# A change to a kernel

A Trainium2 kernel in raw Bass. Each change is traced through the code before it is run; then its result is given, and at the end why.

## The inputs

From the reference program:

~~~python
D_MODEL = 2048
BATCH = 1
SEQ = 256
DEPTH = 1
HEAD_DIM = 128
BRANCH_W = D_MODEL // 2
N_BRANCH = 3
NSA_HEADS = BRANCH_W // HEAD_DIM
NSA_KV_HEADS = NSA_HEADS // 4
NSA_GROUP = NSA_HEADS // NSA_KV_HEADS
CMP_BLOCK = 32
CMP_STRIDE = 16
SEL_BLOCK = 64
SEL_TOPK = 16
WINDOW = 512
Q_BLOCK = 128
SEL_QCHUNK = 16
SB_HEADS = BRANCH_W // HEAD_DIM
HG_DK = 128
HG_DV = 128
HG_HEADS = BRANCH_W // HG_DV
HG_CHUNK = 64
D_FF = 256 * ((8 * D_MODEL // 3 + 255) // 256)
CONV_W = 3
REL_BUCKETS = 32
REL_MAX_DIST = 128
EPS = 1e-6
NEG = -1e30
TINY = 1e-30
NSA_Q = NSA_HEADS * HEAD_DIM
NSA_KV = NSA_KV_HEADS * HEAD_DIM
NSA_GATE = 3 * NSA_HEADS
SB_W = SB_HEADS * HEAD_DIM
HG_KW = HG_HEADS * HG_DK
HG_VW = HG_HEADS * HG_DV
SPLIT_SIZES = (NSA_Q,) + (NSA_KV,) * 6 + (NSA_GATE,) + (SB_W,) * 3 + (HG_KW, HG_KW, HG_VW, HG_VW, N_BRANCH * D_MODEL)
IN_COLS = sum(SPLIT_SIZES)
N_HEADS = 4
BRANCH_WIDTH = N_HEADS * HEAD_DIM
N_BRANCHES = 4
DIFF_DIM = HEAD_DIM // 2
IDX_HEADS = 16
def setup_inputs(seed=0):
    out = dict(first_inputs(seed))
    for name, value in second_inputs(seed + 1).items():
        if name != "x":
            out[name + "_2"] = value
    return out
def setup_inputs(seed=0):
    import zlib
    import numpy as np
    out = dict(_drawn_inputs(seed))
    spreads = {}
    factors = {'norm_attn': 3.96,
     'nsa_q_gain': 8.0,
     'nsa_k_gain': 8.0,
     'cmp_pos': 8.0,
     'rel_bias': 7.347,
     'hg_norm_gain': 8.0,
     'norm_ffn': 4.158,
     'conv_b': 4.206,
     'diff_lq1_2': 64.0,
     'diff_lk1_2': 6.183,
     'diff_lq2_2': 42.048,
     'diff_lk2_2': 31.096,
     'diff_subln_w_2': 42.788,
     'norm_w_2': 3.713,
     'fox_b_f_2': 8.0}
    for name, (base, spread) in spreads.items():
        noise = np.random.default_rng([zlib.crc32(name.encode()), seed]).standard_normal(out[name].shape)
        drawn = base * np.exp(spread * noise) if base else spread * noise
        out[name] = jnp.asarray(drawn.astype(out[name].dtype))
    for name, factor in factors.items():
        out[name] = (out[name] * factor).astype(out[name].dtype)
    return out
~~~

## The kernel

This version passes the check below. Parts that the changes do not touch are left out, as marked.

~~~python
from contextlib import ExitStack
import math
import concourse.bass as bass
import numpy as np
from concourse import mybir
F32 = mybir.dt.float32
F32R = mybir.dt.float32r
I32 = mybir.dt.int32
ALU = mybir.AluOpType
ACT = mybir.ActivationFunctionType
AX = mybir.AxisListType.X
T = 256
P = 128
D = 2048
KT = D // P
HEADS = 8
# ... lines 17 to 19 left out
FT = FF // P
# ... lines 21 to 29 left out
SCALE = float(P) ** -0.5
# ... lines 31 to 37 stand in the diff
N_SB = 24
N_SB1 = 8
N_HG = 32
N_CW = 4
N_G = 16
N_Y = 8
N_O = 16
N_UP = 2 * FT
N_DN = FT
N_B = 57
N_Z = 16
N_Y2 = 4
B_SB = N_NSA
B_CW = B_SB + N_SB1
B_SB2 = B_CW + N_CW
B_HG = B_SB2 + N_SB - N_SB1
B_G = B_HG + N_HG
B_G0 = B_G + 2 * N_G
B_Y = B_G0 + N_G
B_O = B_Y + 3 * N_Y
B_UP = B_O + N_O
B_DN = B_UP + N_UP
B_B = B_DN + N_DN
# ... lines 61 to 65 left out
def use(n):
    if n <= B_CW:
        return n
    if n <= B_DN:
        return n - N_CW
    return n - N_CW - N_DN - max(0, min(n - B_Y2, 4 * N_Y2))
# ... lines 72 to 85 left out
N_BROW = HEADS + 3 * HEADS2 + 1
R_DSA, R_DIFF, R_DIL, R_FOX = HEADS, HEADS + 4, HEADS + 8, HEADS + 12
ROWW = 512
PITCH = ROWW + 1
BK = 66
def build(nc, wstream, xT_d, const_d, vec_d, tab_d, hot_d, out):
    bias_d = nc.dram_tensor("bias_scratch", (N_BROW, P, PITCH), F32, kind="Internal").ap()
# ... lines 93 to 95 left out
    with ExitStack() as ctx:
# ... lines 97 to 105 left out
        def at(name, shape, offset, dt=F32):
# ... lines 107 to 117 left out
        A = at("arena", [P, 92, T], o_ar)
        SCR = at("scratch", [P, KT * T], o_ar + 76 * TILE)
        XT = at("XT", [P, KT, T], o_ar + 76 * TILE)
        GL = at("GL", [P, KT * T], o_hl)
# ... lines 122 to 124 left out
        brow = A[:, 74:76, :].rearrange("p a b -> p (a b)")
# ... lines 126 to 147 left out
        gates = small("gates", T)
# ... lines 149 to 155 left out
        fsig = [gates, vc]
# ... lines 157 to 160 left out
        gring = [[SCR[:, 3072 + i * T:3072 + (i + 1) * T] for i in range(4)],
                 [A[:, 56, :], A[:, 57, :], gates[:, :], vc[:, :]]]
        assert top[0] <= nc.sbuf_usable_end, (top[0], nc.sbuf_usable_end)
        sqsum, sqt = gates, vc
# ... lines 165 to 167 left out
        gps = [ctx.enter_context(nc.psum_tensor(f"gemm{i}", [P, 512], F32)) for i in range(2)]
        M = ctx.enter_context(nc.psum_tensor("mix", [P, 6, 512], F32))
        sums = [M[:, b, 0:T] for b in (5, 5, 0, 5)]
        def early_bank(r, j):
            return gps[(use((0, B_UP, B_B)[r]) + j) % 2][:, :] if j < 2 or j > 5 else M[:, j - 1, :]
        def halves(bank):
            return bank.rearrange("p (c t) -> p t c", c=2)
        names = """gains_in ones_in const_in tab_in bias_rows bias_evac bias_out
            sq_ready sq_sum acc_ready xg_ready xg_h xg_l f_taps hp_ready rstd_ready ss_ready ln_ready fin_out hh_ready h_ready
            hi_ready lo_ready gemm_done evac_done
            act_step dve_step g0_sig
            nsa_sq nsa_ss nsa_rstd nsa_qk blk_f blk_h blk_l gelu_a gelu_b gelu_ready gelu_t gelu_c
            cmp2 cmp_sq cmp_ss cmp_rstd cmp_ready vt_ready vt_done gt_ready gexp gate_ready
# ... lines 181 to 196 left out
        class Step:
            def __init__(self, eng, sem):
                self.eng, self.sem, self.n, self.it, self.per = eng, sem, 0, 0, 0
            def mark(self, ins):
                ins.then_inc(self.sem, 1)
                self.n += 1
                return ins
            def hold(self):
                self.eng.wait_ge(self.sem, self.n + self.it * self.per)
            def link(self, ins):
                self.mark(ins)
                self.hold()
        def blocks(eng, n0, count, body, step=None, per=0):
            loops = count // RING
            if loops > 1:
                with eng.Fori(0, loops) as it:
                    if step:
                        step.it, step.per = it, per * RING
                        began = step.n
# ... lines 216 to 248 left out
        def _(sp):
# ... lines 250 to 254 left out
            def spill(layer, first, u0):
                def body(n, slot, turn, i, j):
                    reload(n, slot, turn, i, j)
                    sp.wait_ge(s["evac_done"], i + (u0 + 1))
# ... lines 259 to 270 left out
            blocks(sp, 0, B_G, reload)
            blocks(sp, B_G, 2 * N_G, spill(0, 0, use(B_G)))
            blocks(sp, B_G0, B_G2 - B_G0, reload)
            blocks(sp, B_G2, 4 * N_G, spill(1, 2 * N_G, use(B_G2)))
# ... lines 275 to 281 left out
        def _(pool):
# ... lines 283 to 293 stand in the diff
                pool.dma_start(btile[i % 2][:, 0:T], flat[:, 127:127 + T]).then_inc(bias_in[i % 2], 16)
# ... lines 295 to 304 left out
            for h in range(HEADS):
# ... lines 306 to 313 stand in the diff
                beside(B_Y + 2 + k)
                gates_back(0, GL[:, :], k)
            for k in range(4):
                beside(B_Y + N_Y + k)
                if k == 0:
                    pool.wait_ge(s["evac_done"], use(B_Y + N_Y))
# ... lines 320 to 323 left out
            for k in range(4):
                pool.wait_ge(s["evac_done"], use(B_O + 4 * k + 4))
                pool.dma_start(x1_d[:, quarter(k), :], XT1[:, quarter(k), :]).then_inc(s["x_saved"], 16)
            pool.wait_ge(s["x_saved"], 64)
            for k in range(4):
                beside(B_DN + k)
# ... lines 330 to 336 stand in the diff
                pool.wait_ge(s["xd_done"], done)
# ... lines 338 to 340 left out
            for k in range(3 * HEADS2):
# ... lines 342 to 344 left out
                elif k == 1:
                    pool.wait_ge(s["evac_done"], use(B_Z))
# ... lines 347 to 364 left out
        def _(pe):
# ... lines 366 to 369 left out
            def mm2(bank, w, mh, mx, slot, first, last):
                def high():
                    return pe.matmul(bank.rearrange("p (c t) -> p c t", c=2), whi[slot][:, w], mx, start=first, stop=last)
                def low():
                    return pe.matmul(bank[:, 0:T], wlo[slot][:, w], mh, start=False, stop=False)
# ... lines 375 to 381 left out
            def project(n0, count, mh, ml, kt=KT, fresh=None):
                u0 = use(n0)
                def body(n, slot, turn, i, j):
                    pe.wait_ge(s["lo_ready"], n + 1)
                    u, bank = u0 + i, (u0 + j) % 2
                    if not (isinstance(u, int) and u < 2):
                        pe.wait_ge(s["evac_done"], u - 1)
                    for c in range(BT // kt):
                        for k in range(kt):
                            if fresh and k % fresh[2] == 0:
                                pe.wait_ge(fresh[0], fresh[1] + k // fresh[2] + 1)
                            if kt == KT:
                                ins = mm2(gps[bank][:, :], cols(k), mh(k), ml(k), slot, k == 0, k == KT - 1)
                            else:
                                ins = mm3(gps[bank][:, c * T:(c + 1) * T], cols(c * kt + k),
                                          mh(k), ml(k), slot, k == 0, k == kt - 1)
                    ins.then_inc(s["gemm_done"], 1)
                blocks(pe, n0, count, body)
            def pair(n0, sem, marks, mh, mx, between=None):
                u0, k0 = use(n0), 0
                pe.wait_ge(s["evac_done"], u0 - 1)
                for count, k1 in marks:
                    pe.wait_ge(sem, count)
                    for b in range(2):
                        if k0 == 0:
                            pe.wait_ge(s["lo_ready"], n0 + b + 1)
                            pe.wait_ge(s["evac_done"], u0 + b - 1)
# ... lines 409 to 415 left out
            def hk(k):
                return HH[:, k, :]
            def xk(k):
                return HX[:, k::KT, :]
            def ux(r, k):
                return UX[r][:, k::U_STEP[r], :]
            at = [0]
            def advance(count, fresh=None):
                project(at[0], count, hk, xk, fresh=fresh)
                at[0] += count
            def norm_sums(r):
                bank = sums[r]
                if r != 0:
                    pe.wait_ge(s["acc_ready"], r)
                    ins = pe.matmul(bank, ones, sqsum[:, :], start=True, stop=r != 2)
                if r in (0, 2):
                    pe.wait_ge(s["ones_in"], 16)
                    pe.wait_ge(s["sq_sum"], 4 if r == 0 else 7)
                    ins = pe.matmul(bank, ones, SQ[r][:, 0, :], start=r == 0, stop=True)
                ins.then_inc(s["ss_ready"], 1)
            def early(r, n0, began, count):
                for j in range(began, began + count):
                    n = n0 + j
                    pe.wait_ge(s["lo_ready"], n + 1)
                    if j > 5:
                        pe.wait_ge(s["evac_done"], use(n0) + j - 5)
                    for k in range(KT):
                        if r == 0 and j == 0 and k % 4 == 0:
                            pe.wait_ge(s["xg_l"], k // 4 + 1)
                        ins = mm2(early_bank(r, j), cols(k), UH[r][:, k, :], ux(r, k), n % RING, k == 0, k == KT - 1)
                    ins.then_inc(s["gemm_done"], 1)
            def turn(ps, src, n=P, p0=0):
                return pe.transpose(ps, src, ident[p0:p0 + n, p0:p0 + n])
            early(0, 0, 0, 3)
# ... lines 450 to 457 stand in the diff
# ... lines 458 to 462 left out
            advance(N_SB1 - 2)
            pe.wait_ge(s["blk_l"], 2)
            for b in range(N_CW):
# ... lines 466 to 468 left out
                for i in range(BT):
# ... lines 470 to 472 left out
# ... lines 473 to 486 stand in the diff
                ins = turn(M[:, 5, j * 30:j * 30 + 30], SCR[0:30, 768 + j * P:768 + (j + 1) * P], 30)
# ... lines 488 to 516 left out
            for h in range(HEADS):
# ... lines 518 to 526 left out
                turn(M[0:N_CMP, 5, SEG:512], sc[:, 0:15]).then_inc(s["nsa_pt"], 1)
# ... lines 528 to 537 left out
            pe.wait_ge(s["nsa_out"], HEADS)
# ... lines 539 to 573 left out
            pe.wait_ge(s["evac_done"], use(B_G))
            pe.wait_ge(s["sb_out"], HEADS)
# ... lines 576 to 604 left out
            for h in range(HEADS):
# ... lines 606 to 616 left out
            for n in range(3):
                pe.wait_ge(s["o_l"], n + 1)
                n0 = B_Y + n * N_Y
                project(n0, N_Y, lambda k: OH[n % 2][:, k, :], lambda k: OL[n % 2][:, k, :], 8)
            pair(B_O, s["mg_l"], [(i + 1, 2 * i + 2) for i in range(N_Y)], hk, xk)
# ... lines 622 to 630 stand in the diff
                if half:
                    pe.wait_ge(s["evac_done"], use(B_DN))
# ... lines 633 to 642 left out
                n0 = B_DN + half * (N_DN // 2)
                down(n0, n0 % RING, 0, 0, 0, first=True)
                blocks(pe, n0 + 1, N_DN // 2 - 2, lambda n, slot, t_, i, j: down(n, slot, t_, i + 1, j))
                n1 = n0 + N_DN // 2 - 1
                pe.wait_ge(s["f_lo"], FT)
# ... lines 648 to 658 stand in the diff
            for r in range(2):
                for i in range(8):
                    v = (8, 20, 32, 44)[2 * r + i // 4] + i % 4
                    for t in range(2):
                        ins = turn(M[:, i // 2, (i % 2) * T + t * P:(i % 2) * T + t * P + P], A[:, v, t * P:t * P + P])
# ... lines 664 to 666 left out
            for t in range(2):
                ins = turn(M[:, 4, t * 32:t * 32 + 20], A[64:84, 56, t * P:t * P + P], 20, 64)
# ... lines 669 to 714 left out
            for i in range(4 * HEADS2):
# ... lines 716 to 722 left out
                turn(M[:, 2, T:SEG], e[:, P:T]).then_inc(s["at_pt"], 1)
# ... lines 724 to 755 left out
        def _(act):
            me = Step(act, s["act_step"])
            f = act.activation
            def split(n, slot, turn):
                act.wait_ge(raw_in[slot], (turn + 1) * 16)
# ... lines 761 to 775 left out
            def to_scratch(began):
                def take(n, bank, i, j, it):
                    c = i + began
                    act.wait_ge(s["evac_done"], c + (use(B_G0) + 1))
# ... lines 780 to 782 left out
            stages = ((0, B_G0, lambda i: None), (B_G0, B_Y, to_scratch), (B_B, B_Y2, lambda i: None))
            at = [0]
            def advance(count):
                while count:
                    first, end, take = [x for x in stages if x[0] <= at[0] < x[1]][0]
                    n = min(count, end - at[0])
                    plain(at[0], n, take(at[0] - first))
                    at[0] += n
                    count -= n
# ... lines 792 to 795 left out
            def high(r, k):
                act.wait_ge(s["hp_ready"], 4 * r + k + 1)
                c = slice(4 * k, 4 * k + 4)
                f(HH[:, c, :], NM[r][:, c, :], ACT.Copy).then_inc(s["hh_ready"], 1)
            def early_high(r, count, c):
# ... lines 801 to 807 stand in the diff
                    if r == 0 and j == 0:
                        act.wait_ge(s["bias_rows"], 1)
# ... lines 810 to 818 stand in the diff
                act.wait_ge(x_in[k], 16)
# ... lines 820 to 824 left out
                    split(0, 0, 0)
# ... lines 826 to 839 stand in the diff
            f(SCR[:, 0:3072], SCR[:, 0:3072], ACT.Exp, scale=-0.5).then_inc(s["nsa_rstd"], 1)
            advance(2)
# ... lines 842 to 848 stand in the diff
            f(x2, x, ACT.Square).then_inc(s["gelu_a"], 1)
            act.wait_ge(s["vt_ready"], 1)
            f(tiles(14, 16), M[:, 2, :], ACT.Copy)
            f(tiles(18, 20), M[:, 3, :], ACT.Copy).then_inc(s["vt_done"], 1)
            act.wait_ge(s["gt_ready"], 1)
# ... lines 854 to 861 left out
            me.link(f(kc[:, 0:30], M[:, 1, 0:30], ACT.Copy))
# ... lines 863 to 871 left out
            def nsa_exps(h):
                act.wait_ge(s["nsa_max"], h + 1)
                seg = [SE[:, 0:T], SE[:, SEG:SEG + T], SE[:, T:SEG], SE[:, SEG + T:768], sc[:, 0:15], sc[:, 16:23]]
                for i, e in enumerate(seg):
# ... lines 876 to 878 left out
            for h in range(HEADS):
# ... lines 880 to 884 left out
                if h + 1 < HEADS:
                    nsa_exps(h + 1)
# ... lines 887 to 893 stand in the diff
            def logs(h):
# ... lines 895 to 898 left out
                me.link(f(ln, M[:, b, 0:SEG], ACT.Abs))
                me.link(f(ln, ln, ACT.Exp, scale=-1.0))
# ... lines 901 to 903 left out
            for h in range(HEADS):
# ... lines 905 to 907 left out
                if h + 1 < HEADS:
# ... lines 909 to 914 left out
            act.wait_ge(s["evac_done"], use(B_G))
            act.wait_ge(s["sb_out"], HEADS)
# ... lines 917 to 953 left out
            me.hold()
# ... lines 955 to 962 left out
            def gate(n, g, chunks):
                for k in chunks:
                    act.wait_ge(gate_in[n % 3], 64 * (n // 3) + 16 * (k + 1))
                    f(g[:, k * 1024:(k + 1) * 1024], g[:, k * 1024:(k + 1) * 1024], ACT.Sigmoid).then_inc(s["g_sig"], 1)
# ... lines 967 to 969 left out
# ... lines 970 to 975 stand in the diff
            operand(2)
            for i in range(N_Y):
                plain(B_Y + N_Y + i, 1)
                if i % 2 == 0:
                    gate(0, GL, (i // 2,))
            for i in range(N_Y):
                if i < N_Y - 1:
                    plain(B_Y + 2 * N_Y + i, 1)
                if i % 2 == 0:
                    gate(1, SCR, (i // 2,))
# ... lines 986 to 989 left out
            def xg_high(n, bank, i, j, it):
# ... lines 991 to 995 left out
            def conv(n, bank, i, j):
                act.wait_ge(s["evac_done"], i + (use(B_UP) + 1))
# ... lines 998 to 1018 left out
# ... lines 1019 to 1033 stand in the diff
            hi(FT - 1, (FT - 1) % 2)
# ... lines 1035 to 1043 left out
            early_high(2, 4 + KT + 3, slice(8, 12))
# ... lines 1045 to 1052 stand in the diff
                    v = (8, 20, 32, 44)[2 * r + i]
# ... lines 1054 to 1064 left out
            me.link(f(lsf[:, 8:16], lsf[:, 0:8], ACT.Abs))
            me.link(f(lsf[:, 8:16], lsf[:, 8:16], ACT.Exp, scale=-1.0))
# ... lines 1067 to 1097 left out
            act.wait_ge(s["evac_done"], use(B_G2))
# ... lines 1099 to 1111 left out
            gate(2, tiles(0, 16), (0, 1))
            advance(1)
            gate(2, tiles(0, 16), (2, 3))
            advance(1)
# ... lines 1116 to 1124 stand in the diff
            plain(B_O2 - 1, 1)
# ... lines 1126 to 1128 left out
        def _(dve):
            me = Step(dve, s["dve_step"])
            tt, ts, stt = dve.tensor_tensor, dve.tensor_scalar, dve.scalar_tensor_tensor
            def split(n, slot, turn):
                dve.wait_ge(s["hi_ready"], n + 1)
                tt(wlo[slot][:, :], raw[slot][:, :], whi[slot][:, :].bitcast(F32), ALU.subtract).then_inc(s["lo_ready"], 1)
            def ahead(n, slot, turn):
# ... lines 1136 to 1138 left out
                split(n + AHEAD, s2 % RING, turn + s2 // RING)
            loop = [0]
            def plain(n0, count, u0=0, take=None, per=0):
                def body(n, slot, turn, i, j):
# ... lines 1143 to 1153 left out
            def to_arena(dst0):
                def take(n, u0, i, j):
                    dve.wait_ge(s["gemm_done"], n + 1)
                    join(tile(i + dst0), gps[(u0 + j) % 2][:, :]).then_inc(s["evac_done"], 1)
                return take
            def to_gates(n, u0, i, j):
                dve.wait_ge(s["gemm_done"], n + 1)
                join(gates[:, :], gps[(u0 + j) % 2][:, :]).then_inc(s["evac_done"], 1)
            def to_ring(layer, began):
                def take(n, u0, i, j):
# ... lines 1164 to 1170 left out
                    join(gring[layer][r], gps[(u0 + j) % 2][:, :]).then_inc(s["evac_done"], 1)
                return take
            def to_scratch(began):
                def take(n, u0, i, j):
# ... lines 1175 to 1179 left out
                    join(d, gps[(u0 + j) % 2][:, :]).then_inc(s["evac_done"], 1)
# ... lines 1181 to 1186 left out
            def advance(count):
                while count:
                    first, end, take = [x for x in stages if x[0] <= at[0] < x[1]][0]
                    n = min(count, end - at[0])
                    plain(at[0], n, use(at[0]), take(at[0] - first))
                    at[0] += n
                    count -= n
            def factor(r):
                dve.wait_ge(s["ln_ready"], r + 1)
                dve.reciprocal(rstd[:, :], rstd[:, :]).then_inc(s["rstd_ready"], 1)
# ... lines 1197 to 1201 left out
            def normed(r, k, sem):
                c = slice(4 * k, 4 * k + 4)
                tt(NM[r][:, c, :], XG[r][:, c, :], rstd[:, :].unsqueeze(1).to_broadcast([P, 4, T]), ALU.mult).then_inc(sem, 1)
            def low(r, k):
                dve.wait_ge(s["hh_ready"], 4 * r + k + 1)
                c = slice(4 * k, 4 * k + 4)
                tt(HL[:, c, :], NM[r][:, c, :], HH[:, c, :].bitcast(F32), ALU.subtract).then_inc(s["h_ready"], 1)
# ... lines 1209 to 1213 left out
            def early(r, n0, take):
                if r == 0:
                    dve.wait_ge(s["sq_ready"], 4)
                    for i, a in enumerate((8, 4, 2, 1)):
                        fold(SQ[0], a, i + 1)
                ahead(n0, n0 % RING, n0 // RING)
                if r == 2:
                    dve.wait_ge(s["sq_ready"], 6)
# ... lines 1222 to 1228 stand in the diff
                    tt(d, d, rstd[:, :], ALU.mult).then_inc(s["evac_done"], 1)
                    if j:
# ... lines 1231 to 1240 stand in the diff
                me.mark(tt(sqt[:, :], x, x, ALU.mult))
# ... lines 1242 to 1246 left out
            def no_squares():
                dve.memset(sqt[:, :], 0.0)
                me.mark(dve.memset(sqsum[:, :], 0.0))
            def summed(r):
                me.hold()
# ... lines 1252 to 1268 left out
            early_low(0, 4, slice(12, 16))
# ... lines 1270 to 1285 stand in the diff
                for g in range(KV):
                    for lh in range(2):
                        view = src[:, g, 16 * lh:16 * lh + 16 * N_CMP].rearrange("p (n l) -> p l n", l=16)
# ... lines 1289 to 1299 stand in the diff
            tt(e, x2, x, ALU.mult).then_inc(s["gelu_b"], 1)
# ... lines 1301 to 1305 left out
            for c, (t, k) in enumerate(((1, 1), (1, 2), (0, 1), (0, 2), (1, 0), (0, 0))):
# ... lines 1307 to 1312 left out
            me.mark(dve.memset(sc[:, :], 0.0))
# ... lines 1314 to 1316 left out
            me.hold()
            advance(1)
            SE = SCR[:, 0:768]
            def nsa_logits(h):
# ... lines 1321 to 1332 left out
                me.link(max_rows(st[:, 21:22], sc[:, 16:23]))
# ... lines 1334 to 1341 stand in the diff
                seg = [SE[:, 0:T], SE[:, SEG:SEG + T], SE[:, T:SEG], SE[:, SEG + T:768], sc[:, 0:15], sc[:, 16:23]]
# ... lines 1343 to 1349 stand in the diff
            dve.wait_ge(s["evac_done"], use(B_HG))
            ts(tiles(20, 28), tiles(20, 28), SCALE, None, ALU.mult).then_inc(s["sb_q"], 1)
            def logs(h):
                ln, rz, lm = sb_buf(h)[0:3]
                dve.wait_ge(s["sb_lg"], h + 1)
                me.link(tt(lm, rz, ln, ALU.add))
# ... lines 1356 to 1359 left out
            for h in range(HEADS):
                aa = sb_buf(h)[3]
                dve.wait_ge(s["sb_a"], h + 1)
                stt(aa, aa, 3e38, cst[:, C_SBM:C_SBM + SEG], ALU.min, ALU.mult).then_inc(s["sb_am"], 1)
# ... lines 1364 to 1370 stand in the diff
                m = 1 << lv
                X, F = (tiles(a, a + 8).rearrange("p (b two m) -> p b two m", two=2, m=m) for a in (36, 52))
# ... lines 1373 to 1379 stand in the diff
            tt(AA, sco, ident.unsqueeze(1).to_broadcast([P, 16, P]), ALU.mult).then_inc(s["hg_a"], 1)
            dve.wait_ge(s["hg_a"], 1)
            for lv in range(8):
# ... lines 1383 to 1387 left out
                end = F[:, :, 0, m - 1:m].to_broadcast([P, nb, m])
                if lv:
                    dve.wait_ge(s["hg_s"], lv + 1)
                    to_seam(lv)
                    mask = cst[:, C_HGM + (lv - 1) * P:C_HGM + lv * P].bitcast(I32).unsqueeze(1).to_broadcast([P, 16, P])
# ... lines 1393 to 1413 left out
            def branch(first, uses, mg, tmp, gate, began=0, sigs=0):
                def take(n, u0, i, j):
                    dve.wait_ge(s["gemm_done"], n + 1)
                    if not first:
                        dve.wait_ge(s["g_sig"], sigs + (began + i) // 2 + 1)
                    for c in range(uses):
                        b, at = (u0 + j * uses + c) % 2, ((i + began) * uses + c) * 2
                        g, d = lookup(gate, at, 512), lookup(mg, at, 512)
                        if first:
                            tt(d, gps[b][:, :], g, ALU.mult).then_inc(s["evac_done"], 1)
                        else:
                            tt(tmp[b], gps[b][:, :], g, ALU.mult).then_inc(s["evac_done"], 1)
                            dve.wait_ge(s["evac_done"], u0 + i * uses + c + 1)
# ... lines 1427 to 1432 left out
            def residual(r, x):
                def take(n, u0, i, j):
                    dve.wait_ge(s["gemm_done"], n + 1)
                    d = x[:, i, :] if isinstance(i, int) else x[:, bass.ds(i, 1), :].rearrange("p o t -> p (o t)")
                    bank = gps[(u0 + j) % 2]
                    me.link(tt(d, d, bank[:, T:2 * T], ALU.add))
                    tt(d, d, bank[:, 0:T], ALU.add).then_inc(s["evac_done"], 1)
                    dve.wait_ge(s["evac_done"], u0 + i + 1)
                    square_up(r, d, i)
# ... lines 1442 to 1447 stand in the diff
            dve.wait_ge(s["g0_sig"], N_G)
            no_squares()
            plain(B_Y, N_Y, use(B_Y), branch(True, 1, MG, tmp, SCR))
            dve.wait_ge(s["evac_done"], use(B_Y + N_Y))
            n, half = B_Y + N_Y, N_Y // 2
            plain(n, half, use(n), branch(False, 1, MG, tmp, GL, 0, 0))
            operand(2)
            plain(n + half, half, use(n + half), branch(False, 1, MG, tmp, GL, half, 0))
            for i in range(N_Y):
# ... lines 1457 to 1459 left out
                branch(False, 1, MG, tmp, SCR, i, 4)(n, use(n), 0, 0)
# ... lines 1461 to 1480 left out
            def taps(u, i, j, pair):
# ... lines 1482 to 1486 left out
                me.link(stt(c[:, 1:T], product[:, 0:T - 1], col(1), c[:, 1:T], ALU.mult, ALU.add))
                stt(c[:, 2:T], product[:, 0:T - 2], col(0), c[:, 2:T], ALU.mult, ALU.add).then_inc(s["f_taps"], 1)
                if j % 2:
# ... lines 1490 to 1492 left out
                    me.link(tt(e[:, :], e[:, :], cbuf[:, b, 0, :], ALU.mult))
# ... lines 1494 to 1501 left out
                tt(l, cbuf[:, b, 0, :], h.bitcast(F32), ALU.subtract).then_inc(s["f_lo"], 1)
# ... lines 1503 to 1518 stand in the diff
# ... lines 1519 to 1532 left out
            dve.wait_ge(s["gemm_done"], B_B)
# ... lines 1534 to 1541 left out
            second_half(12, 14, gps[0][:, :])
            second_half(14, 16, gps[1][:, :])
# ... lines 1544 to 1546 left out
            early_low(2, 4 + KT + 3, slice(8, 12))
# ... lines 1548 to 1555 stand in the diff
            tmv = tm[:, :].rearrange("p (t c) -> p t c", t=2)
            dve.wait_ge(s["tm_c"], 2)
            tt(lsf[:, 0:8].rearrange("p (t h) -> p t h", t=2), tmv[:, :, 16:20],
               vec[:, V_BF:V_BF + 4].unsqueeze(1).to_broadcast([P, 2, 4]), ALU.add).then_inc(s["fs_ln"], 1)
            advance(1)
            dve.wait_ge(s["lam_e"], 1)
            me.link(tt(lam[:, 8:9], lam[:, 5:6], lam[:, 4:5], ALU.subtract))
            lambda_init = 0.8 - 0.6 * math.exp(0.0)
            me.link(ts(lam[:, 9:10], lam[:, 8:9], -lambda_init, None, ALU.add))
# ... lines 1565 to 1568 left out
            ts(SCR[:, 0:1024].rearrange("p (a b) -> p a b", b=P), ls.unsqueeze(2).to_broadcast([P, 8, P]),
# ... lines 1570 to 1572 left out
            me.link(dve.tensor_copy(lsf[:, 32:40], M[:, 4, 0:8]))
            advance(1)
            i = HEADS
            dve.wait_ge(bias_in[0], 32 * (HEADS // 2 + 1))
# ... lines 1577 to 1612 left out
            def logits(i):
                kind, n, E = stretch(i)
                dve.wait_ge(s["at_s"], i + 1)
                if kind < 3:
                    bi = HEADS + 1 + i
# ... lines 1618 to 1625 left out
                if kind == 0:
                    me.link(tt(E, E, acc, ALU.add))
# ... lines 1628 to 1630 left out
                me.link(max_rows(smax[:, 0:n, 1], e2[:, :, T:SEG]))
                ts(st[:, 0:2 * n], st[:, 16:16 + 2 * n], -1.0, None, ALU.mult).then_inc(s["at_max"], 1)
# ... lines 1633 to 1640 stand in the diff
                    me.link(ts(st[:, 18:20], st[:, 18:20], lam[:, 9:10], None, ALU.mult))
                for t, w in enumerate((slice(0, T), slice(T, SEG))):
                    ins = ts(E[:, w], E[:, w], st[:, 16 + t:17 + t], None, ALU.mult)
                if kind == 2:
                    me.link(ins)
# ... lines 1646 to 1658 stand in the diff
            dve.wait_ge(s["z_sig"], 4)
            zt = [tiles(58 + 4 * b, 62 + 4 * b) for b in range(4)]
            for b in range(4):
                me.mark(tt(zt[b], zt[b], tiles(12 * b + 4, 12 * b + 8), ALU.mult))
                if b == 1:
                    advance(1)
            me.hold()
# ... lines 1666 to 1678 left out
            def gated(i):
# ... lines 1680 to 1682 left out
                gate = (tiles(0, 16), SCR, GL, SCR)[n]
                y = M[:, 2 * (i % 2):2 * (i % 2) + 2, :].rearrange("p a b -> p (a b)")
                tt(tmp2[i % 2] if n else MG2[:, c], y, gate[:, c], ALU.mult).then_inc(s["y2_out"], 1)
# ... lines 1686 to 1726 left out
    for row, b in ((0, _bucket(dist, 16, 128)), (32, _bucket(dist, 16, 2048))):
# ... lines 1728 to 1732 left out
def _columns(w):
    k = w.shape[0] // P
    per = BT // k
# ... lines 1736 to 1800 left out
    ins = {"wstream": stream, "xT": np.ascontiguousarray(a["x"][0].reshape(T, KT, P).transpose(2, 1, 0)),
           "consts": const, "vecs": vec, "tables": tab, "onehot": hot}
# ... lines 1803 to 1808 left out
~~~

## The check

Each version is built for the chip and then run in the instruction-level simulator with its race detector on. The run must end, and the outputs must be finite and agree with the reference within bounds. A version can fail by a data race, a semaphore race, a deadlock, NaN or inf, wrong values, a read of memory that it has not written, or a refusal by the build. The simulator fills memory that was never written with NaN and refuses most reads of bytes that still belong to an earlier tile.

## Change 1, to the kernel above

~~~diff
--- before.py
+++ after.py
@@ -31,7 +31,10 @@
 SEG = 384
 RING = 4
 AHEAD = 3
-EARLY = 8
+EARLY = (8, 16, 8)
+NORM_AT = ((1, 2, 3, 4), (2, 4, 6, 8), (1, 2, 3, 4))
+HIGH_AT = ((2, 3, 4, 5), (4, 6, 8, 10), (2, 3, 4, 5))
+LOW_AT = ((3, 4, 5, 6), (6, 8, 10, 12), (3, 4, 5, 6))
 BT = 16
 BLK = BT * P
 N_NSA = 21
@@ -283,11 +286,10 @@
             pool.dma_start(tab[0:BK, :], tab_d).then_inc(s["tab_in"], 16)
             pool.dma_start(hot[0:BK, :], hot_d).then_inc(s["tab_in"], 16)
             pool.wait_ge(s["bias_evac"], 1)
-            def rows_out(a, b):
-                pool.dma_start(bias_d[a:b, :, 0:ROWW], brow[a:b, :].unsqueeze(1).to_broadcast([b - a, P, ROWW])
+            for row in range(N_BROW):
+                pool.dma_start(bias_d[row:row + 1, :, 0:SEG], brow[row:row + 1, 0:SEG].unsqueeze(1).to_broadcast([1, P, SEG])
                                ).then_inc(s["bias_out"], 16)
-            rows_out(0, HEADS)
-            pool.wait_ge(s["bias_out"], 16)
+                pool.wait_ge(s["bias_out"], 16 * (row + 1))
             def bias(row, i):
                 flat = bias_d[row].rearrange("a b -> (a b)")
                 flat = flat[0:P * ROWW].rearrange("(p c) -> p c", c=ROWW)
@@ -306,8 +308,6 @@
                 if h >= 2:
                     pool.wait_ge(s["nsa_logit"], h - 1)
                 bias(h, h)
-                if h == 2:
-                    rows_out(HEADS, N_BROW)
             for r in range(4):
                 pool.wait_ge(gate_out[r], 8 * 16)
             for k in range(4):
@@ -330,7 +330,6 @@
                 pool.dma_start(XR[:, quarter(k), :], x1_d[:, quarter(k), :]).then_inc(s["x_back"], 16)
             i = HEADS
             pool.wait_ge(s["nsa_logit"], HEADS)
-            pool.wait_ge(s["bias_out"], 32)
             pool.wait_ge(s["f_taps"], N_UP)
             bias(R_FOX, i)
             for half, done in enumerate((1, 4)):
@@ -450,8 +449,8 @@
             norm_sums(0)
             pe.wait_ge(s["tab_in"], 32)
             pe.matmul(M[0:N_BROW, 0, :], tab[0:BK, :], hot[0:BK, :], start=True, stop=True).then_inc(s["bias_rows"], 1)
-            early(0, 0, 3, EARLY - 3)
-            at[0] = EARLY
+            early(0, 0, 3, EARLY[0] - 3)
+            at[0] = EARLY[0]
             advance(1, (s["h_ready"], 0, 4))
             advance(N_NSA - at[0])
             pe.wait_ge(s["const_in"], 32)
@@ -473,14 +472,16 @@
                     pe.matmul(h, blkL[:, j, o], whi[n % RING][:, cols(i)], start=False, stop=False)
                     ins = pe.matmul(h, blkH[:, j, o], wlo[n % RING][:, cols(i)], start=False, stop=l == CMP_L - 1)
                 ins.then_inc(s["gemm_done"], 1)
+                if b == 1:
+                    for i, v in enumerate((14, 15, 18, 19)):
+                        for t in range(2):
+                            ins = turn(M[:, 2 + i // 2, (i % 2) * T + t * P:(i % 2) * T + t * P + P], A[:, v, t * P:t * P + P])
+                    ins.then_inc(s["vt_ready"], 1)
+                if b == 2:
+                    for t in range(2):
+                        ins = turn(M[:, 4, t * 24:t * 24 + 24], gates[0:24, t * P:t * P + P], 24)
+                    ins.then_inc(s["gt_ready"], 1)
             at[0] += N_CW
-            for i, v in enumerate((14, 15, 18, 19)):
-                for t in range(2):
-                    ins = turn(M[:, 2 + i // 2, (i % 2) * T + t * P:(i % 2) * T + t * P + P], A[:, v, t * P:t * P + P])
-            ins.then_inc(s["vt_ready"], 1)
-            for t in range(2):
-                ins = turn(M[:, 4, t * 24:t * 24 + 24], gates[0:24, t * P:t * P + P], 24)
-            ins.then_inc(s["gt_ready"], 1)
             advance(2)
             pe.wait_ge(s["gelu_ready"], 1)
             for j in range(2):
@@ -622,9 +623,9 @@
             project(B_O + 2, N_O - 2, hk, xk)
             pair(B_UP, s["xg_l"], [(4 + KT - 1, KT - 1), (4 + KT, KT)], lambda k: UH[1][:, k, :], lambda k: ux(1, k),
                  (1, KT - 1))
-            early(1, B_UP, 2, EARLY - 2)
-            project(B_UP + EARLY, 1, hk, xk, fresh=(s["h_ready"], 4, 4))
-            project(B_UP + EARLY + 1, N_UP - EARLY - 1, hk, xk)
+            early(1, B_UP, 2, EARLY[1] - 2)
+            project(B_UP + EARLY[1], 1, hk, xk, fresh=(s["h_ready"], 4, 4))
+            project(B_UP + EARLY[1] + 1, N_UP - EARLY[1] - 1, hk, xk)
             pe.wait_ge(s["f_lo"], FT - 2)
             banks = [M[:, b, :] for b in range(6)] + [gps[0], gps[1]]
             for half in range(2):
@@ -648,11 +649,13 @@
                 down(n1, n1 % RING, 0, N_DN // 2 - 1, 0, last=True)
             pe.wait_ge(s["xd_done"], 3)
             pair(B_B, s["xg_l"], [(4 + KT + i + 1, 4 * i + 4) for i in range(4)], lambda k: UH[2][:, k, :],
-                 lambda k: ux(2, k), (2, 12))
+                 lambda k: ux(2, k))
             pe.wait_ge(s["xd_done"], 4)
-            early(2, B_B, 2, EARLY - 2)
-            project(B_B + EARLY, 1, hk, xk, fresh=(s["h_ready"], 8, 4))
-            project(B_B + EARLY + 1, N_B - EARLY - 1, hk, xk)
+            early(2, B_B, 2, 1)
+            norm_sums(2)
+            early(2, B_B, 3, EARLY[2] - 3)
+            project(B_B + EARLY[2], 1, hk, xk, fresh=(s["h_ready"], 8, 4))
+            project(B_B + EARLY[2] + 1, N_B - EARLY[2] - 1, hk, xk)
             at[0] = B_Z
             advance(1)
             pe.wait_ge(s["evac_done"], use(B_Z))
@@ -801,7 +804,7 @@
                 act.wait_ge(s["xg_ready"], count)
                 f(UH[r][:, c, :], XG[r][:, c, :], ACT.Copy).then_inc(s["xg_h"], 1)
             def early(r, n0):
-                for j in range(EARLY):
+                for j in range(EARLY[r]):
                     ahead(n0 + j, (n0 + j) % RING, (n0 + j) // RING)
                     if j == 0:
                         root(r)
@@ -810,9 +813,9 @@
                         f(brow[0:N_BROW, :], M[0:N_BROW, 0, :], ACT.Copy).then_inc(s["bias_evac"], 1)
                     if r == 2 and j == 1:
                         act.wait_ge(s["x2_saved"], 32)
-                    if 2 <= j <= 5:
-                        high(r, j - 2)
-                act.wait_ge(s["evac_done"], use(n0 + EARLY))
+                    if j in HIGH_AT[r]:
+                        high(r, HIGH_AT[r].index(j))
+                act.wait_ge(s["evac_done"], use(n0 + EARLY[r]))
             act.preload_act_table_set("sqrt_and_others")
             for k in range(4):
                 c = slice(4 * k, 4 * k + 4)
@@ -826,14 +829,14 @@
             act.wait_ge(s["ones_in"], 16)
             split(2, 2, 0)
             early(0, 0)
-            at[0] = EARLY
-            advance(N_NSA - EARLY)
+            at[0] = EARLY[0]
+            advance(N_NSA - EARLY[0])
             act.wait_ge(s["const_in"], 32)
             act.wait_ge(s["evac_done"], use(B_SB))
             f(SCR[:, 0:2048], tiles(0, 8), ACT.Square)
             f(SCR[:, 2048:2560], tiles(12, 14), ACT.Square)
             f(SCR[:, 2560:3072], tiles(16, 18), ACT.Square).then_inc(s["nsa_sq"], 1)
-            advance(2)
+            advance(3)
             act.wait_ge(s["nsa_ss"], 1)
             me.link(f(SCR[:, 0:3072], M[:, :, :].rearrange("p a b -> p (a b)"), ACT.Ln,
                       bias=cst[:, C_EPS:C_EPS + 1], scale=1.0 / P))
@@ -842,7 +845,7 @@
             for j in range(2):
                 act.wait_ge(s["blk_f"], j + 1)
                 f(blkH[:, j, :], blkF[:, j, :], ACT.Copy).then_inc(s["blk_h"], 1)
-            advance(N_SB1 - 4 + N_CW)
+            advance(N_SB1 - 5 + N_CW)
             act.wait_ge(s["gemm_done"], B_CW + N_CW)
             x, x2, e = (SCR[0:30, i * T:(i + 1) * T] for i in range(3))
             me.link(f(x, M[0:30, 0, 0:T], ACT.Copy))
@@ -887,7 +890,7 @@
                 advance(1)
                 act.wait_ge(s["nsa_o"], h + 1)
                 f(A[:, h, :], M[:, 3, 0:T], ACT.Copy).then_inc(s["nsa_out"], 1)
-            act.wait_ge(s["bias_out"], 32)
+            act.wait_ge(s["bias_out"], 16 * N_BROW)
             act.wait_ge(s["sbv_t"], 1)
             f(tiles(36, 44), M[:, 0:4, :].rearrange("p a b -> p (a b)"), ACT.Copy).then_inc(s["sbv_done"], 1)
             advance(1)
@@ -970,6 +973,7 @@
             advance(1)
             act.wait_ge(s["hg_out"], 1)
             operand(0)
+            advance(1)
             operand(1)
             advance(B_Y - at[0])
             plain(B_Y, N_Y)
@@ -1019,15 +1023,15 @@
             def up(n, slot, turn, i, j):
                 ahead(n, slot, turn)
                 conv(n, (use(B_UP) + j) % 2, i, j)
-            for i in range(EARLY):
+            for i in range(EARLY[1]):
                 j = i % 4
                 ahead(B_UP + i, (B_UP + i) % RING, (B_UP + i) // RING)
                 if i == 0:
                     root(1)
                 conv(B_UP + i, (use(B_UP) + i) % 2, i, j)
-                if 2 <= i <= 5:
-                    high(1, i - 2)
-            with act.Fori(EARLY // 4, N_UP // 4) as it:
+                if i in HIGH_AT[1]:
+                    high(1, HIGH_AT[1].index(i))
+            with act.Fori(EARLY[1] // 4, N_UP // 4) as it:
                 pair_of[0] = it
                 for j in range(4):
                     up(it * 4 + (B_UP + j), (B_UP + j) % RING, it + (B_UP + j) // RING, it * 4 + j, j)
@@ -1045,8 +1049,8 @@
             early_high(2, 4 + KT + 4, slice(12, 16))
             plain(B_B - 1, 1)
             early(2, B_B)
-            at[0] = B_B + EARLY
-            advance(N_B + 1 - EARLY)
+            at[0] = B_B + EARLY[2]
+            advance(N_B + 1 - EARLY[2])
             for r in range(2):
                 act.wait_ge(s["v2_t"], r + 1)
                 for i in range(2):
@@ -1116,9 +1120,9 @@
             plain(B_Y2, N_Y2)
             for i in range(N_Y2, 4 * N_Y2):
                 n, k = i // N_Y2, i % N_Y2
+                gate(2 + n, (SCR, GL, SCR)[n - 1], (k,))
                 if i < 4 * N_Y2 - 1:
                     plain(B_Y2 + i, 1)
-                gate(2 + n, (SCR, GL, SCR)[n - 1], (k,))
                 if n == 3 and k:
                     merged_high(s["y2_sum"], 2 * N_Y2 + k, 16, k - 1, 4)
             merged_high(s["y2_sum"], 3 * N_Y2, 16, N_Y2 - 1, 4)
@@ -1222,7 +1226,7 @@
                     for i, a in enumerate((4, 2, 1)):
                         fold(SQ[2], a, i + 5)
                 factor(r)
-                for j in range(EARLY):
+                for j in range(EARLY[r]):
                     dve.wait_ge(s["gemm_done"], n0 + j + 1)
                     d = A[:, j, :] if take is None else btile[j % 2][:, 0:T]
                     me.link(join(d, early_bank(r, j)))
@@ -1231,10 +1235,10 @@
                         ahead(n0 + j, (n0 + j) % RING, (n0 + j) // RING)
                     if take:
                         take(j)
-                    if 3 <= j <= 6:
-                        low(r, j - 3)
-                    if 1 <= j <= 4:
-                        normed(r, j - 1, s["hp_ready"])
+                    if j in LOW_AT[r]:
+                        low(r, LOW_AT[r].index(j))
+                    if j in NORM_AT[r]:
+                        normed(r, NORM_AT[r].index(j), s["hp_ready"])
             def square_up(r, x, i):
                 me.hold()
                 me.link(tt(sqsum[:, :], sqsum[:, :], sqt[:, :], ALU.add))
@@ -1270,16 +1274,17 @@
             for n in range(1, AHEAD):
                 split(n, n, 0)
             early(0, 0, None)
-            at[0] = EARLY
-            advance(N_NSA - EARLY)
+            at[0] = EARLY[0]
+            advance(N_NSA - EARLY[0])
             dve.wait_ge(s["const_in"], 32)
-            advance(2)
+            advance(3)
             dve.wait_ge(s["nsa_rstd"], 1)
             for a, b, g in ((0, 8, V_QG), (12, 14, V_KG + 1), (16, 18, V_KG + 2)):
                 o = {0: 0, 12: 2048, 16: 2560}[a]
                 ins = stt(tiles(a, b), tiles(a, b), vec[:, g:g + 1], SCR[:, o:o + (b - a) * T], ALU.mult, ALU.mult)
             ins.then_inc(s["nsa_qk"], 1)
             dve.wait_ge(s["nsa_qk"], 1)
+            advance(1)
             for j in range(2):
                 src = tiles(8 + 2 * j, 10 + 2 * j).rearrange("p (g t) -> p g t", g=KV)
                 dst = blkF[:, j, :].rearrange("p (l g n) -> p l g n", l=CMP_L, g=KV)
@@ -1289,11 +1294,11 @@
                         pos = vec[:, V_POS + j * CMP_L + 16 * lh:V_POS + j * CMP_L + 16 * lh + 16]
                         ins = tt(dst[:, 16 * lh:16 * lh + 16, g, :], view, pos.unsqueeze(2).to_broadcast([P, 16, N_CMP]), ALU.add)
                 ins.then_inc(s["blk_f"], 1)
-            advance(2)
+            advance(1)
             for j in range(2):
                 dve.wait_ge(s["blk_h"], j + 1)
                 tt(blkL[:, j, :], blkF[:, j, :], blkH[:, j, :].bitcast(F32), ALU.subtract).then_inc(s["blk_l"], 1)
-            advance(N_SB1 - 4 + N_CW)
+            advance(N_SB1 - 5 + N_CW)
             x, x2, e, G = (SCR[0:30, i * T:(i + 1) * T] for i in range(4))
             dve.wait_ge(s["gelu_a"], 1)
             me.link(ts(x2, x2, 0.044715, 1.0, ALU.mult, ALU.add))
@@ -1334,8 +1339,6 @@
                 ts(st[:, 0:6], st[:, 16:22], -1.0, None, ALU.mult).then_inc(s["nsa_max"], 1)
             nsa_logits(0)
             for h in range(HEADS):
-                if h:
-                    advance(1)
                 dve.wait_ge(s["nsa_exp"], h + 1)
                 me.link(dve.reciprocal(st[:, 16:22], st[:, 8:14]))
                 me.link(tt(st[:, 24:30], st[:, 16:22], gate6[:, h * 6:h * 6 + 6], ALU.mult))
@@ -1343,7 +1346,7 @@
                 for i, e in enumerate(seg):
                     ins = ts(e, e, st[:, 24 + i:25 + i], None, ALU.mult)
                 ins.then_inc(s["nsa_p"], 1)
-                advance(1 if h else 2)
+                advance(2)
                 if h + 1 < HEADS:
                     nsa_logits(h + 1)
                 advance(1)
@@ -1364,7 +1367,7 @@
                 if h + 1 < HEADS:
                     logs(h + 1)
                 advance(2)
-            advance(B_G + 1 - at[0])
+            advance(B_G + 2 - at[0])
             dve.wait_ge(s["hg_ln"], 1)
             me.link(stt(tiles(52, 60), tiles(52, 60), 0.0, SCR[:, 0:2048], ALU.min, ALU.subtract))
             def to_seam(lv):
@@ -1373,7 +1376,6 @@
                 end = F[:, :, 0, m - 1:m].to_broadcast([P, 1024 // m, m])
                 tt(X[:, :, 0, :], end, F[:, :, 0, :], ALU.subtract).then_inc(s["hg_x0"], 1)
             to_seam(0)
-            advance(1)
             dve.wait_ge(s["hg_s"], 1)
             sco = M[:, 0:4, :].rearrange("p a b -> p (a b)").rearrange("p (i t) -> p i t", t=P)
             AA = tiles(8, 16).rearrange("p (i t) -> p i t", t=P)
@@ -1442,6 +1444,7 @@
                 return take
             advance(1)
             operand(0)
+            advance(1)
             operand(1)
             advance(B_Y - at[0])
             MG, tmp = tiles(52, 68), (tiles(68, 70), tiles(70, 72))
@@ -1503,16 +1506,16 @@
             u0 = u = use(B_UP)
             early(1, B_UP, lambda i: taps(u + i, i, i % 4, i // 2))
             began = me.n
-            with dve.Fori(EARLY // 4, N_UP // 4) as it:
-                me.it, me.per, me.n = it, 6, began - EARLY // 4 * 6
+            with dve.Fori(EARLY[1] // 4, N_UP // 4) as it:
+                me.it, me.per, me.n = it, 6, began - EARLY[1] // 4 * 6
                 for j in range(4):
                     dve.wait_ge(s["gemm_done"], it * 4 + (B_UP + j + 1))
                     join(btile[j % 2][:, 0:T], gps[(u0 + j) % 2][:, :]).then_inc(s["evac_done"], 1)
                     ahead(it * 4 + (B_UP + j), (B_UP + j) % RING, it + (B_UP + j) // RING)
                     dve.wait_ge(s["evac_done"], it * 4 + (u + j + 1))
                     taps(it * 4 + (u + j), it * 4 + j, j, it * 2 + j // 2)
-                assert me.n == began - (EARLY // 4 - 1) * 6
-            me.it, me.per, me.n = 0, 0, began + 6 * (N_UP // 4 - EARLY // 4)
+                assert me.n == began - (EARLY[1] // 4 - 1) * 6
+            me.it, me.per, me.n = 0, 0, began + 6 * (N_UP // 4 - EARLY[1] // 4)
             ffn_low(FT - 1, (FT - 1) % 2)
             plain(B_DN, N_DN // 2)
             no_squares()
@@ -1548,8 +1551,8 @@
             early_low(2, 4 + KT + 4, slice(12, 16))
             plain(B_B - 1, 1)
             early(2, B_B, None)
-            at[0] = B_B + EARLY
-            advance(N_B + 1 - EARLY)
+            at[0] = B_B + EARLY[2]
+            advance(N_B + 1 - EARLY[2])
             lv = vec[:, V_LAM:V_LAM + 4].rearrange("p (a b) -> p a b", b=2)
             tt(lam[:, 0:2], lv[:, :, 0], lv[:, :, 1], ALU.mult).then_inc(s["lam_p"], 1)
             advance(2)
@@ -1633,8 +1636,6 @@
             logits(0)
             for i in range(4 * HEADS2):
                 kind, n, E = stretch(i)
-                if i:
-                    advance(1)
                 dve.wait_ge(s["at_exp"], i + 1)
                 me.link(dve.reciprocal(st[:, 16:16 + 2 * n], st[:, 8:8 + 2 * n]))
                 if kind == 2:
@@ -1646,13 +1647,16 @@
                     for t, (a, b) in enumerate(((0, T), (T, SEG))):
                         ins = stt(E[:, a:b], E[:, SEG + a:SEG + b], st[:, 18 + t:19 + t], E[:, a:b], ALU.mult, ALU.add)
                 ins.then_inc(s["at_p"], 1)
-                advance(1 if i else 2)
+                advance(2)
                 if i + 1 < 4 * HEADS2:
                     logits(i + 1)
                 advance(1)
             advance(2)
             dve.wait_ge(s["df_rstd"], 1)
-            me.link(dve.reciprocal(SCR[:, 0:1024], SCR[:, 0:1024]))
+            for b in range(2):
+                me.mark(dve.reciprocal(SCR[:, b * 512:b * 512 + 512], SCR[:, b * 512:b * 512 + 512]))
+                advance(1)
+            me.hold()
             me.link(stt(tiles(24, 28), tiles(24, 28), vec[:, V_SUB:V_SUB + 1], SCR[:, 0:1024], ALU.mult, ALU.mult))
             me.link(ts(tiles(24, 28), tiles(24, 28), 1.0 - lambda_init, None, ALU.mult))
             dve.wait_ge(s["at_out"], 4 * HEADS2)
~~~

### Trace

1. Hunks, in order.
- Constants: `EARLY` becomes `(8, 16, 8)`; `NORM_AT`, `HIGH_AT` and `LOW_AT` hold the iterations for the norm pieces.
- Pool: the bias rows go out one DMA each, 384 columns instead of 512, with `bias_out` waited after each; the second batch and its wait of 32 go.
- PE: `EARLY[r]` in each early phase; the V and gate transposes move into the `N_CW` loop (M banks 2, 3, 4; `vt_ready`, `gt_ready`); `norm_sums(2)` moves from `pair` to after `early(2, B_B, 2, 1)`.
- ACT: `high` by table, `advance` counts 2 to 3 and -4 to -5, `bias_out` wait of `16 * N_BROW`, one advance between operands, gate before plain in the last merge.
- DVE: `low` and `normed` by table, shifted advances around NSA, HG and the second attention, loop base for the up projection, reciprocal in two halves.

2. Bias rows. `N_BROW = 8 + 3*4 + 1 = 21`, given `HEADS2` of 4 (R_DIFF is R_DSA + 4). The write puts row p at flat offset p*513, columns 0..383. The read takes p*512 + 127 + t = p*513 + (127 + t - p). For p = 0, t = 255 the column is 382; for p = 127, t = 0 it is 0. Does the shorter row leave unwritten bytes in this read? No: 0..382 lies inside 384. The last wait is 16*21 = 336, the same as ACT's `16 * N_BROW`, and Pool waits for it before the first `bias`. One DMA is in flight at a time on this semaphore, so the Trainium skill's DMA page warning about two transfers filling one count does not bite. ACT's later wait sees the full count.

3. Transposes inside the `N_CW` loop. The `nsa_ss` sums occupy all six M banks and ACT's `Ln` reads them. PE waits `blk_l` for 2 before the loop; `blk_l` follows DVE's wait on `nsa_rstd`, which ACT signals after the linked `Ln`. Can a transpose into banks 2, 3 or 4 overlap that read? No, that chain closes it. ACT reads the block result `M[0:30, 0, ...]` and `M[:, 1, 0:30]`, so the loop's targets appear to be elsewhere; the lines forming `h` are left out.

4. Advance counts before the gelu. DVE: 3 + 1 + 1 + (8 - 5 + 4) = 12. ACT: 3 + 2 (the shown `advance(2)`) + 7 = 12. Before, both had 2 + 2 + 8 = 12. The NSA loop had 2 + 1 for h = 0 and 1 + 1 + 1 afterwards; now it is 2 + 1 each. Totals agree at 3.

5. `early` with r = 0, 8 uses. Tables for r = 0: normed at 1..4, high at 2..5, low at 3..6, the same as the old ranges. Unchanged.

6. PE `early` with r = 1, 16 uses. The call is `early(1, B_UP, 2, EARLY[1] - 2)`, so j runs 2..15. The bank is `gps[(use((0, B_UP, B_B)[r]) + j) % 2]` if `j < 2 or j > 5`, else `M[:, j - 1, :]`. The waits are `pe.wait_ge(s["lo_ready"], n + 1)` and, for `j > 5`, `pe.wait_ge(s["evac_done"], use(n0) + j - 5)`. Let u0 = use(B_UP) and E be the gemm bank of j = 0.
- j = 6: bank E, last held by j = 0; wait u0 + 1 means j = 0 evacuated. Right.
- j = 7: other bank, last held by j = 1; wait u0 + 2. Right.
- j = 8: bank E, last held by j = 6; wait is u0 + 3, meaning only j = 2 evacuated. The needed value is u0 + 7.
- j = 9: wait u0 + 4; needed u0 + 8.
- j = 15: wait u0 + 10, so j = 9 evacuated; its bank was last held by j = 13, needing u0 + 14.
The distance of six is right only while the two gemm banks have four M banks between their uses; that ended at j = 7 with the old constant 8.

7. Does another wait order j = 8 after the read of j = 6? The candidate is `lo_ready`. DVE runs, per j: wait `gemm_done` n0 + j + 1, `me.link(join(d, early_bank(r, j)))`, multiply with `evac_done`, then `if j:` `ahead(n0 + j, ...)`, which does `split(n + AHEAD, ...)` with `AHEAD = 3`. PE at j = 8 needs `lo_ready` = n0 + 9, the split of block n0 + 8, made in DVE iteration 5, after the join of j = 5. Iteration 6 is not covered. At j = 15 the split is made in iteration 12; the join of 13 is not covered.

8. Could ACT supply the order? Its loop does `ahead(B_UP + i, ...)` and then `conv`, which waits `evac_done` at i + use(B_UP) + 1. Block n0 + 8 is split high in iteration 5, which stands after conv of 4, so it carries evacuation of 4 only. The reuse of its weight slot, block n0 + 4, can ask for `gemm_done` of that block, which is PE's own progress. DVE's `split` also waits `hi_ready`, with the same reach. `fresh` waits occur only at the project after the early phase, and `xg_l` inside `early` only for r = 0. So nothing orders the join of 6 before the matmul of 8.

9. What collides? PE's j = 8 first matmul, `start=k == 0`, writes the whole gemm bank E over 128 partitions while DVE's join of j = 6 may still read it. DVE may lag: iteration 5 ends with more work, and iterations before it include `taps` with waits on ACT, plus `normed` at 4 and 6 and `low` at 6. PE spends one block (j = 7) between them, which is time and not an order. The skill's PSUM page says a TensorE write with a VectorE read of one bank and quadrant raises a collision. The first pair is j = 6 against j = 8, and every j up to 15 repeats it.

10. Deadlock in the r = 1 tables? normed 2, 4, 6, 8; high 4, 6, 8, 10; low 6, 8, 10, 12. DVE's low of piece 0 at iteration 6 needs ACT iteration 4, whose conv needs `evac_done` u0 + 5, signalled at DVE iteration 4. Piece 3: DVE iteration 12 needs ACT iteration 10, evacuation u0 + 11. No cycle. `Fori(4, 22)` follows; `me.n` starts at began - 24, gains 6, and the assert expects began - 18. It holds.

11. `early` with r = 2. PE runs j = 2 before `norm_sums(2)`. It needs `lo_ready` n0 + 3, the split of n0 + 2, made before `early` on DVE. The fold to `sq_sum` 7 precedes `factor`, so `ss_ready` comes without waiting for an evacuation. j = 2 uses M bank 1 and the sums bank 0. No cycle, no shared bank. j stops at 7, so the six-apart wait is right here.

12. Remaining: splitting the `df_rstd` reciprocal adds two advances; the lines that would balance them (1666-1678) are left out, so this is not decided. The halves cover 0..1023 and `me.hold()` stands before their reader.

13. Weighing. The missing order on the gemm banks at j = 8..15 of the up projection is absent on every schedule, and comes before the second-layer hunks. Nothing printed earlier fails. The change should be reported as a PSUM data race between PE's write and DVE's join; wrong values would be only its consequence.

Verdict before the run: it fails with a data race (chance of passing: 4 in 100).

### Result

The version failed with a data race.

~~~text
PsumBankConflict: PSUM bank conflict (core 0): DVE READ(gemm1) and the earlier PE WRITE(gemm1) both use PSUM bank 1, partitions 0-31, and nothing orders them: the earlier instruction is PE instruction #6549 and engine DVE is only synchronized with PE instructions through #6509.
Prior Instruction I-6553 :  PE Matmult out=[dt.float32@gemm1_set:[[512, 128], [1, 256]]] in=[dt.float32r@UX1_80_set+768:[[12288, 128], [1, 256]], dt.float32r@wlo1_58_set+384:[[2048, 128], [1, 128]]] start_tensor_calc=False stop_tensor_calc=False tile_size=(128, 128) tile_position=(0, 0) 
Current Instruction I-15612 : DVE TensorReduce wait:S[gemm_done]>=176 out=[dt.float32@btile0_85_set:[[384, 128], [1, 256]]] in=[dt.float32@gemm1_set:[[512, 128], [1, 256], [256, 2]]] op=AluOpType.add axis=AxisListType.X  update:S[dve_step]++1
~~~

## Trying a fix

Step 6 found it. `gemm_done` >= 176 is DVE's join of j = 6 (169 + 6 + 1); PE's `wlo1` write to `gemm1` is j = 8 (block 177, slot 1). From j = 8, `evac_done` must reach `use(n0) + j - 1`, as in `project`; j = 6 and 7 keep theirs.

~~~diff
--- before.py
+++ after.py
@@ -438,5 +438,5 @@
                     pe.wait_ge(s["lo_ready"], n + 1)
                     if j > 5:
-                        pe.wait_ge(s["evac_done"], use(n0) + j - 5)
+                        pe.wait_ge(s["evac_done"], use(n0) + (j - 5 if j < 8 else j - 1))
                     for k in range(KT):
                         if r == 0 and j == 0 and k % 4 == 0:
~~~

PE at j now waits until DVE has evacuated j - 2, the last user of that gemm bank, for every j from 8 to 15. DVE's evacuation of j - 2 never needs block j, so no cycle arises; `early` with r of 0 or 2 stops at j = 7 and is unchanged. The risk lies in faults hidden behind this one: left-out buffer layouts during the longer phase, and the two added advances after `df_rstd`. Chance of passing: 77 in 100.

The patched version passed the check.

The pass confirms the bank order and bears out the forecast. The patch cures the fault: PE now waits for the evacuation of the bank's last holder. From j = 8 `early_bank` names only the two gemm banks, in the failing version too, so PE can start block j only once j - 2 is evacuated. `early_bank`, which picks the bank, is another place to mend. No hunk was tested alone, and the patched version was not run on a chip.

## Why change 1 failed

The rule is the message's and that of the Trainium skill's PSUM page: a TensorE write and a VectorE read in one bank and quadrant must be ordered. The old `EARLY` = 8 protected these lines, since it ended the loop at j = 7, the last reuse six apart. By that page an overlap on a chip raises `PSUM_COLLISION` and mostly corrupts the read; the chip case was not run.

The trace in hindsight. Step 6 decided it, and steps 7 and 8 closed the other orders. One detail of step 9 is false: it lists `normed` at 6 and `low` at 6 among the work before the join, but in DVE's loop body both stand after the join of j = 6, so they cannot delay it; of the `normed` pieces only those at 2 and 4 come earlier. The missing order does not rest on that detail. Step 3 left the block result's banks to left-out lines, and step 12 left the two added advances undecided. Both places stand unchanged in the patched version, so the check has no objection to them. The bias rows of step 2 and the r = 1 tables of step 10 pass there too.

To carry over. When a loop over rotating PSUM banks is made longer, work out for each new index which index last held its bank, and compare that distance with the one in the evacuation wait.
